# A change to a kernel

A Trainium2 kernel in raw Bass. Each change is traced through the code before it is run; then its result is given, and at the end why.

## The inputs

From the reference program:

~~~python
D_MODEL = 1024
BATCH = 1
SEQ = 512
DEPTH = 1
N_GROUPS = 4
GROUP_WIDTH = D_MODEL // N_GROUPS
HEAD_DIM = 64
GROUP_HEADS = GROUP_WIDTH // HEAD_DIM
CONV_CH = GROUP_WIDTH
CONV_WIDTH = 3
NSA_HEADS = GROUP_HEADS
CMP_LEN = 32
CMP_STRIDE = 16
SLC_LEN = 64
N_SLC = 16
WINDOW = 512
CMP_HIDDEN = GROUP_WIDTH
MLA_HEADS = GROUP_HEADS
Q_LORA = 3 * GROUP_WIDTH // 4
KV_LORA = GROUP_WIDTH // 2
NOPE_DIM = HEAD_DIM
ROPE_DIM = HEAD_DIM // 2
V_DIM = HEAD_DIM
ROPE_THETA = 10000.0
SB_HEADS = GROUP_HEADS
N_BUCKETS = 32
MAX_DISTANCE = 128
D_FF = 4 * D_MODEL
Q_BLOCK = 128
EPS = 1e-6
A_SIZES = [CONV_CH] * 3
NSA_SIZES = [NSA_HEADS * HEAD_DIM] + [HEAD_DIM] * 6 + [3 * NSA_HEADS]
MLA_SIZES = [Q_LORA, KV_LORA, ROPE_DIM]
SB_SIZES = [SB_HEADS * HEAD_DIM] * 3
IN_SIZES = A_SIZES + NSA_SIZES + MLA_SIZES + SB_SIZES
IN_COLS = sum(IN_SIZES)
f32 = jnp.float32
RET_HEADS = 4
RET_DK = 128
RET_DV = 256
RET_CHUNK = 128
GLA_HEADS = 4
GLA_DK = 128
GLA_DV = 256
GLA_RANK = 16
def setup_inputs(seed=0):
    out = dict(first_inputs(seed))
    for name, value in second_inputs(seed + 1).items():
        if name != "x":
            out[name + "_2"] = value
    return out
def setup_inputs(seed=0):
    import zlib
    import numpy as np
    out = dict(_drawn_inputs(seed))
    spreads = {}
    factors = {'conv_b': 3.803,
     'nsa_q_norm': 7.627,
     'nsa_k_norm': 7.966,
     'mla_q_a_norm': 5.567,
     'mla_kv_norm': 3.912,
     'mla_q_norm': 6.123,
     'mla_k_norm': 5.59,
     'norm2_w': 2.71,
     'ret_norm_w_2': 28.0,
     'ret_norm_b_2': 64.0,
     'gla_b_alpha_2': 13.322,
     'gla_norm_w_2': 27.656,
     'attn_sinks_2': 45.512,
     'rel_bias': 3.444,
     'out_norm_w': 3.502,
     'norm_mix_pre_2': 4.314,
     'norm_mix_post_2': 8.0,
     'norm_ffn_pre_2': 7.184,
     'norm_ffn_post_2': 8.0}
    for name, (base, spread) in spreads.items():
        noise = np.random.default_rng([zlib.crc32(name.encode()), seed]).standard_normal(out[name].shape)
        drawn = base * np.exp(spread * noise) if base else spread * noise
        out[name] = __import__('jax').numpy.asarray(drawn.astype(out[name].dtype))
    for name, factor in factors.items():
        out[name] = (out[name] * factor).astype(out[name].dtype)
    return out
~~~

## The kernel

This version passes the check below. Parts that the changes do not touch are left out, as marked.

~~~python
from contextlib import ExitStack
import numpy as np
import concourse.bass as bass
from concourse import mybir
ALU = mybir.AluOpType
ACT = mybir.ActivationFunctionType
F32 = mybir.dt.float32
F32R = mybir.dt.float32r
AX = mybir.AxisListType.X
P = 128
T = 512
N_TAB = 2 * T
NT = T // P
D = 1024
KD = D // P
# ... lines 16 to 20 left out
NH = 4
HD = 64
N_BUCKETS = 32
QKD = 96
F1 = 4 * D // P
HALF1 = F1 // 2
F2 = 2816 // P
HALF2 = F2 // 2
# ... lines 29 to 34 stand in the diff
    at = 0
# ... lines 36 to 44 left out
SWA_HEAD = [[(2 * (c // 4) + hf) * 4 + c % 4 for hf in range(2)] for c in range(8)]
IN_PARTS = ("cq", "n2", "pre", "fpre") + tuple(("ret", h) for h in range(1, 4)) + tuple(("gla", h) for h in range(4))
def plan():
    order, slots = [], {}
    def lin(name, kind, n_slots, *args):
        slots[name] = (sum(n for _, n in slots.values()), n_slots)
        order.append((kind, name) + args)
    def fm(name, src="h"):
        lin(name, "fm", 1, src)
    def together(names, src="h"):
# ... lines 55 to 60 left out
    def quarters(name, src="h"):
        def quarter(k):
            if k == 0:
                held.extend(together([name], src))
            order.append(held[0](k, k + 2))
            if k + 2 == KD:
                order.extend(held[1])
# ... lines 68 to 73 left out
    def attention(pairs, lags=(0, 1, 2, 3)):
# ... lines 75 to 82 left out
        for i, step in enumerate(main):
# ... lines 84 to 92 left out
        for step in filler[n:]:
            put(step)
    def put(step):
        if callable(step):
            step()
        else:
            order.append(step)
    def F(name, src="h"):
        return lambda: fm(name, src)
    def run(steps):
        for step in steps:
            put(step)
# ... lines 105 to 161 left out
    _, ends = together([("wout", c) for c in range(4)])
# ... lines 163 to 171 left out
    for step in [step for step in order if step[0] == "sb_scores"]:
        at = order.index(step)
# ... lines 174 to 178 left out
    def behind(step, moved):
        for m in moved:
            order.remove(m)
        at = order.index(step) + 1
# ... lines 183 to 186 left out
    behind(("att_norm", halves("mla", 1, 1)), [("att_norm", halves("mla", 1, 2))])
# ... lines 188 to 196 stand in the diff
            steps += whole(("br", b, m), "o")
# ... lines 198 to 232 left out
    for c, at in ((1, 0), (2, 3), (3, 5), (4, 8), (5, 10), (6, 13), (7, 15)):
# ... lines 234 to 264 left out
    _, ends = together([first, freed, kept, late])
# ... lines 266 to 272 left out
    for half in range(2):
# ... lines 274 to 280 left out
ORDER, SLOTS = plan()
N_SLOTS = sum(n for _, n in SLOTS.values())
WHOLE = [SLOTS[s[1]][0] for s in ORDER if s[0] == "cmp_up"]
EXTRA, FOURTH, LATE = SLOTS[("fg", 0, 0)][0], SLOTS[("wout", 3)][0], SLOTS[("fu", 0, 1)][0]
EARLY = {("wout2", 3): EXTRA, ("wout2", 5): LATE}
# ... lines 286 to 295 stand in the diff
HALVED = {name for step in ORDER if step[0] == "fmk" and step[-1] == "left" for name in step[1]}
LAST_USE = {}
for n, step in enumerate(ORDER):
    if step[0] in ("tm", "cmp_up") or step[0] == "fm" and step[1] not in TOGETHER:
        LAST_USE[SLOTS[step[1]][0]] = n
# ... lines 301 to 306 stand in the diff
SOFT_AHEAD, SOFT_LEAD = {}, 6
CONV_AT = {SLOTS[("ab", c)][0] + 2: c for c in range(2)}
LAST_MLA = max(n for n, step in enumerate(ORDER) if step[0] == "att_scores" and step[1][0][0] == "mla")
for n, step in enumerate(ORDER):
# ... lines 311 to 321 left out
U_WEIGHT = {"n1": "norm1", "n2": "norm2", "pre_u": "pre", "fpre": "fpre"}
SEMAPHORES = """x_in0 x_in1 x_in2 x_in3 x_back ones_set r_cols mask_in mixer_in kv_in ksw_in kr_in kr_turn kr_again mla_w zeros table_out sq_pe const_in wqb_in misc_in late_in alibi_in alibi_s bias_in y_out
# ... lines 324 to 330 stand in the diff
        self.at = {}
        self.n = {}
        self.sem = {}
    def did(self, name, *key, by=1):
        self.n[name] = self.n.get(name, 0) + by
        assert (name, key) not in self.at, (name, key)
        self.at[(name, key)] = self.n[name]
        return self.sem[name], by
    def after(self, name, *key):
        v = self.at.get((name, key)) or self.known.get((name, key))
        assert v or not self.known, (name, key)
        return self.sem[name], v or 1
# ... lines 343 to 346 left out
def _program(ctx, nc, a, known):
    C = Counts(known)
# ... lines 349 to 355 stand in the diff
    for b in range(8):
        for what in ("bank_full", "bank_free"):
            C.sem[f"{what}{b}"] = ctx.enter_context(nc.semaphore(f"{what}{b}"))
    def sb(name, shape, dt=F32):
        return ctx.enter_context(nc.sbuf_tensor(name, shape, dt))
    bank = [ctx.enter_context(nc.psum_tensor(f"bank{b}", [P, 512], F32)) for b in range(8)]
    x_sb = sb("x_sb", [P, KD, T])
    h_hi, h_lo = sb("h_hi", [P, KD, T], F32R), sb("h_lo", [P, KD, T], F32R)
    w_raw = sb("w_raw", [P, RAW, 1024])
    w_ring = [sb(name, [P, SPL, 1024], F32R) for name in ("w_hi_t", "w_lo_t")]
# ... lines 366 to 372 left out
    with nc.sbuf_tensor("sq_parts", [P, 3, T], F32R) as sq_r:
# ... lines 374 to 377 left out
    tmp = sb("tmp", [P, 2, T])
# ... lines 379 to 381 left out
    u2_lo05 = sb("u2_lo05", [P, 6, T], F32R)
    r_h = sb("r_h", [P, T])
    area = ExitStack()
    def sa(name, shape, dt=F32):
        return area.enter_context(nc.sbuf_tensor(name, shape, dt))
# ... lines 387 to 432 left out
    def sn(name, shape, dt=F32):
        return nsa.enter_context(nc.sbuf_tensor(name, shape, dt))
# ... lines 435 to 453 left out
    nsa.close()
    part.close()
# ... lines 456 to 464 stand in the diff
    sig = sa("sig", [P, 2, T])
    mixers = ExitStack()
    o_hl = [mixers.enter_context(nc.sbuf_tensor(n, [P, KD, T], F32R)) for n in ("o_hi", "o_lo")]
    inner = ExitStack()
    def si(name, shape, dt=F32):
        return inner.enter_context(nc.sbuf_tensor(name, shape, dt))
# ... lines 471 to 475 left out
    def sg(name, shape, dt=F32):
        return fp.enter_context(nc.sbuf_tensor(name, shape, dt))
# ... lines 478 to 503 left out
    mixers.enter_context(nc.sbuf_tensor("up to w_late", [P, KD, T], F32))
    w_late = mixers.enter_context(nc.sbuf_tensor("w_late", [P, 2, 1024], F32R))
    mixers.close()
    w_hi, w_lo = [[t[:, r] for r in range(SPL)] + [w_extra[:, n], w_fourth[:, n], w_late[:, n]] for n, t in enumerate(w_ring)]
# ... lines 508 to 511 left out
# ... lines 512 to 531 stand in the diff
    def ps(name):
        return bank[tenants[name][0]]
    slot_done = {}
# ... lines 535 to 569 left out
    for step in ORDER:
# ... lines 571 to 576 left out
    for step in ORDER:
# ... lines 578 to 584 left out
        if key in UNNORMED:
            return r_h[0:parts, 0:cols]
        return rstd_t[0:(P if key[0] == "mk" else parts), ring_at[key] % 3, 0:cols]
    def h_free(eng, key):
        last = None
        for step in ORDER[:ORDER.index(("u_half", key, 0, 0) if key == "fpre" else ("u", key, 0))]:
            if step[0] == "fm" and step[2] == "h":
# ... lines 592 to 598 stand in the diff
            eng.wait_ge(*evacuated(w[1]))
        elif w[0] == "ev":
            eng.wait_ge(*after(w[1], *w[2:]))
        else:
            eng.wait_ge(C.sem[f"x_in{w[1]}"], 16)
# ... lines 604 to 627 left out
        pb, lo = HD * hf, max(0, qt - 1)
# ... lines 629 to 656 left out
    SB_OFF = [0, 512, 896, 1152]
    sb_order = [(2 * s[1] + hf, s[2]) for s in ORDER if s[0] == "sb_scores" for hf in range(2)]
# ... lines 659 to 681 stand in the diff
            return pe.matmul(out, lhs, rhs, start=start, stop=stop, **kw)
        def mm3(out, wh, wl, xh, xl, start, stop, **kw):
            mm(out, wh, xh, start, False, **kw)
            mm(out, wh, xl, False, False, **kw)
            return mm(out, wl, xh, False, stop, **kw)
# ... lines 687 to 690 left out
        def slot_free(i, ins=None, name=None):
# ... lines 692 to 772 left out
        for step in ORDER:
# ... lines 774 to 890 left out
            elif stage == "tm":
# ... lines 892 to 898 left out
                for t in range(NT):
                    for kk in range(per):
                        k = s * per + kk
                        x_chunk_ready("h", name, k)
                        wsl = slice(kk * (1024 // per), kk * (1024 // per) + cols)
                        ts = slice(t * P, (t + 1) * P)
                        wh, wl = w_hi[RING[i]][:, wsl], w_lo[RING[i]][:, wsl]
# ... lines 906 to 911 left out
                if s == ns - 1:
# ... lines 913 to 918 stand in the diff
                hh, hl = hid1 if name[0] == "down1" else hid2
                nm = (name[0], name[1], o)
# ... lines 921 to 924 left out
                for k in range(nk):
                    g = o * nk + k
                    i = i0 + g // 8
# ... lines 928 to 934 stand in the diff
                    if k == nk - 1:
                        fill(nm, last)
# ... lines 937 to 1200 left out
                    fill(("last", c), mm(ps(("last", c))[:, 0:T // 2], ident[:], f_acc[:, c, halves_t[1]], False, True))
# ... lines 1202 to 1217 left out
    def _(act):
# ... lines 1219 to 1229 left out
        def chain(ins):
            ins.then_inc(C.sem["s_chain"], 1)
            C.n["s_chain"] = C.n.get("s_chain", 0) + 1
            act.wait_ge(C.sem["s_chain"], C.n["s_chain"])
# ... lines 1234 to 1269 left out
            act.activation(f_acc[:, KD - 1, halves_t[hf]], ps(last_f + (hf,))[:, 0:T // 2], ACT.Copy).then_inc(*did("last_c", hf))
# ... lines 1271 to 1286 left out
        def norm(key):
# ... lines 1288 to 1325 left out
            act.activation(rstd(key), ps(("ms", key))[0:rows, 0:cols], ACT.Ln, scale=scale,
                           bias=small[0:rows, e, 6:7]).then_inc(*release(("ms", key)))
# ... lines 1328 to 1331 left out
        def distance_bias(c):
# ... lines 1333 to 1345 stand in the diff
                key = step[1]
                act.wait_ge(*after("sq_v", key, len(norms[key][0]) - 1))
                act.activation(sum_high(key), sq_sum[:], ACT.Copy).then_inc(*did("sq_hi", key))
# ... lines 1349 to 1351 left out
                act.dma_start(a["table"][:, 0:N_TAB], tab).then_inc(C.sem["table_out"], 16)
# ... lines 1353 to 1407 left out
                    act.activation(sig[:, n % 2], ps(name)[:], ACT.Sigmoid).then_inc(*did("gate_s", name))
# ... lines 1409 to 1616 left out
                    act.activation(x_sb[:, c, halves_t[1]], ps(("last", c))[:, 0:T // 2], ACT.Copy).then_inc(*did("last_x", c))
# ... lines 1618 to 1629 left out
    def _(dve):
        def chain(ins):
            ins.then_inc(C.sem["v_chain"], 1)
            C.n["v_chain"] = C.n.get("v_chain", 0) + 1
            dve.wait_ge(C.sem["v_chain"], C.n["v_chain"])
        def own(name, *key):
            dve.wait_ge(*after(name, *key))
        def split(t, hi, lo, *event):
            chain(dve.tensor_copy(hi, t))
            dve.tensor_tensor(lo, t, hi.bitcast(F32), ALU.subtract).then_inc(*did(*event))
            own(*event)
        def squares(key, c):
            srcs, parts, cols, *_ = norms[key]
            if 0 < c < KD - (key not in IN_PARTS):
# ... lines 1644 to 1652 left out
                dve.tensor_tensor(sq_sum[0:parts, 0:cols], b[0] if c == 1 else sq_sum[0:parts, 0:cols], b[1],
                                  ALU.add).then_inc(*did("sq_v", key, c))
        def scaled(key, dst, src, w, parts=P):
            return dve.scalar_tensor_tensor(out=dst, in0=src, scalar=w, in1=rstd(key), op0=ALU.mult, op1=ALU.mult)
        def hidden_low(half, c):
            own("hid_s", ("up1", half, c))
# ... lines 1659 to 1664 stand in the diff
        dve.memset(ones[:], 1.0).then_inc(*did("ones_set"))
        chain(dve.memset(ones64[:], 0.0))
# ... lines 1667 to 1671 left out
        dve.wait_ge(*after("first_hi"))
        dve.tensor_tensor(w_lo[0][:, 512:1024], w_raw[:, 0, 512:1024], w_hi[0].bitcast(F32)[:, 512:1024],
                          ALU.subtract).then_inc(*did("first_lo"))
# ... lines 1675 to 1681 stand in the diff
                   .then_inc(*did("sq_lo", key))
# ... lines 1683 to 1855 left out
            elif stage == "tm" and step[2][0] == "rv":
# ... lines 1857 to 1859 left out
                for t in range(NT):
# ... lines 1861 to 1867 left out
                    ins.then_inc(*release((name, t)))
            elif stage == "tm":
                last_h = (step[2], NT - 1)
# ... lines 1871 to 1878 stand in the diff
                if name[0] == "down1" or name[1] == 1:
                    dst = x_sb[:, o] if name[0] == "down1" else f_acc[:, o]
                    if nm[0] == "down2":
                        dve.wait_ge(*evacuated(("down2", 0, o)))
                    dve.tensor_tensor(dst, ps(nm)[:], dst, ALU.add).then_inc(*release(nm))
                else:
                    dve.tensor_copy(f_acc[:, o], ps(nm)[:]).then_inc(*release(nm))
            elif stage == "cmp_x":
# ... lines 1887 to 1891 left out
                cols = slice(512 * kv, 512 * kv + 512)
                t = cmp_x[:, cols].rearrange("p (j n) -> p j n", n=32)
                chain(dve.memset(cmp_x[:, cols], 0.0))
                for half in range(2):
                    ins = dve.tensor_tensor(t[:, 8 * half:8 * half + 8, 0:N_CMP],
# ... lines 1897 to 1900 left out
            elif stage == "nsa_apply" and step[1] == "ksw":
                own("rstd", "ksw")
                rs = rstd("ksw")
                for dst, p0 in ((kw_d, HD), (ks_d, 0)):
                    ins = dve.scalar_tensor_tensor(out=dst[p0:p0 + HD], in0=ks_d[p0:p0 + HD], scalar=col("nsa_k", 1)[p0:p0 + HD],
# ... lines 1906 to 2170 left out
                dve.tensor_tensor(kf[:, h % 2], kf[:, h % 2], g_ed[:], ALU.mult).then_inc(*did("gla_v", "kd", h))
# ... lines 2172 to 2232 left out
    def _(pool):
# ... lines 2234 to 2246 left out
        def soft_parts(pair, kt):
            w = T - kt * P
            for h in (2 * pair, 2 * pair + 1):
                sp = sb_s[:, sb_order.index((h, kt)) % 2, 0:w]
                hi, lo = [half[:, h % 2, SB_OFF[kt]:SB_OFF[kt] + w] for half in (sb_hi, sb_lo)]
                pool.wait_ge(*evacuated(("z", h, kt)))
                if h >= 2 and kt == NT - 1:
                    pool.wait_ge(*full(("r", h - 2, 0)))
# ... lines 2255 to 2261 stand in the diff
                    soft_parts(*tile)
                conv(CONV_AT[i])
# ... lines 2264 to 2270 stand in the diff
                pool.wait_ge(*full(("br", 2, KD - 1)))
            elif i == FOURTH:
                pool.wait_ge(*full(("sc", ("mla", NH - 1, NT - 1))))
            elif i in BEHIND:
# ... lines 2275 to 2292 stand in the diff
                pool.wait_ge(*after("last_t", hf, c))
                pool.tensor_tensor(x_sb[:, c, side], x_sb[:, c, side], f_acc[:, c, side], ALU.add)\
                    .then_inc(*did("last_sum", hf, c))
    @block.sync
    def _(sp):
# ... lines 2298 to 2301 left out
        def bias_rows():
            sp.wait_ge(C.sem["table_out"], 16)
            t, row = a["table"].tensor, 640 + 1024
            for h in range(NH):
                first = h * row + T - CMP_LEN + 1 - CMP_STRIDE * (N_CMP - 1)
                sp.dma_start(cb_t[h * N_CMP:(h + 1) * N_CMP],
                             bass.AP(tensor=t, offset=first, ap=[[CMP_STRIDE, N_CMP], [1, T]])).then_inc(C.sem["bias_in"], 16)
# ... lines 2309 to 2315 stand in the diff
            loads.remove(moved)
            loads.insert(1 + next(n for n, step in enumerate(loads) if step[1] == ahead), moved)
# ... lines 2318 to 2324 stand in the diff
                    if i in WHOLE:
                        u = WHOLE.index(i)
                        if u >= NW:
                            sp.wait_ge(*slot_done[WHOLE[u - NW]])
# ... lines 2329 to 2340 stand in the diff
                    sp.dma_start(rb[p0:p0 + N_BUCKETS, :], a["rel_bias"]).then_inc(C.sem["misc_in"], 16)
            elif stage == "fm" and name == "cqr":
                for t, src in ((w2k[:], "w2k"), (w2v[:], "w2v"), (ident[:], "ident"), (flip4, "flip4"),
                               (rope_c[:], "rope_c"), (rope_s[:], "rope_s")):
                    sp.dma_start(t, a[src]).then_inc(C.sem["mixer_in"], 16)
# ... lines 2346 to 2421 left out
    blocks = w.reshape(nk, P, KD, P).transpose(2, 0, 1, 3).reshape(KD * nk, P, P)
    return blocks.reshape(-1, 8, P, P).transpose(0, 2, 1, 3).reshape(-1, P, 1024)
def _weights(v):
    w1 = v["w_in"][0]
    sizes = [256] * 3 + [256] + [64] * 6 + [12] + [192, 128, 32] + [256] * 3
    at = np.concatenate([[0], np.cumsum(sizes)])
# ... lines 2428 to 2431 left out
    slot = {"kvc": one(np.concatenate([kc, vc], 1)), "ksw": one(np.concatenate([ks, kw], 1)),
# ... lines 2433 to 2441 left out
    for c, s in enumerate(_fm(v["w_out"][0])):
        slot[("wout", c)] = s
    for half in range(2):
# ... lines 2445 to 2450 stand in the diff
    at = np.concatenate([[0], np.cumsum(sizes)])
    rq, rk, rv, rg, gq, gk, gv, gg, ga, sq, sk, sv, gate = [w2[:, at[i]:at[i + 1]] for i in range(len(sizes))]
# ... lines 2453 to 2462 left out
    pairs = [h for c in SWA_HEAD for h in c]
# ... lines 2464 to 2479 left out
    for half in range(2):
# ... lines 2481 to 2489 left out
    return np.concatenate([of(name, n) for name, (_, n) in SLOTS.items()])
def _params(v):
    f = v["x"].dtype
    cols = lambda w: np.pad(w, (0, -len(w) % P)).reshape(-1, P).T
# ... lines 2494 to 2507 left out
    return np.ascontiguousarray(np.concatenate(parts, axis=1).astype(f))
# ... lines 2509 to 2528 left out
    a["table"] = nc.dram_tensor("table", (NH, 640 + 1024), F32, kind="Internal").ap()
# ... lines 2530 to 2542 left out
~~~

## The check

Each version is built for the chip and then run in the instruction-level simulator with its race detector on. The run must end, and the outputs must be finite and agree with the reference within bounds. A version can fail by a data race, a semaphore race, a deadlock, NaN or inf, wrong values, a read of memory that it has not written, or a refusal by the build. The simulator fills memory that was never written with NaN and refuses most reads of bytes that still belong to an earlier tile.

## Change 1, to the kernel above

~~~diff
--- before.py
+++ after.py
@@ -29,6 +29,7 @@
 GC = 64
 NGC = T // GC
 RAW = 3
+N_ALONE = 8
 SPL = 3
 PCOL = {}
 def _columns():
@@ -188,9 +189,19 @@
     behind(("att_pv", halves("mla", 1, 0)), [("att_scores", halves("mla", 1, 3)), ("y_out", 0)])
     behind(("att_turn", halves("mla", 1, 1)), [("sq", ("y", 1), 0), ("sq", ("y", 1), 1)])
     for half in range(2):
-        for c in range(half == 0, HALF1):
+        alone = range(1, N_ALONE) if half == 0 else ()
+        for c in alone:
+            if c == N_ALONE - 1:
+                run([("st_pre", ("pair", 0, N_ALONE)), ("st_x",)])
             fm(("up1", half, c))
+            run([("st_" + what,) for what, at in (("norm", 2), ("sum", 3), ("split", 4)) if c == at])
+        if half == 0:
+            put(("st_x_rest",))
+        for c in range(N_ALONE * (half == 0), HALF1, 2):
+            lin(("pair", half, c), "pair", 2)
         down(("down1", half), HALF1, "pre")
+        if half == 0:
+            order.insert(len(order) - 1, ("st_pre", ("pair", 1, 0)))
     def branch(b, after_gates=(), whole=lambda name, src="h": [F(name, src)]):
         steps = whole(("gate", b, 0)) + whole(("gate", b, 1)) + list(after_gates)
         for m in range(KD):
@@ -286,10 +297,49 @@
 SPLIT = [i for i in range(N_SLOTS) if i not in WHOLE and i not in EARLY.values()]
 for name, early in EARLY.items():
     SPLIT.insert(SPLIT.index(SLOTS[name][0]), early)
-RINGED = [i for i in SPLIT if i not in (EXTRA, FOURTH, LATE)]
-RING = {i: n % SPL for n, i in enumerate(RINGED)}
+PAIRS = {SLOTS[step[1]][0]: step[1] for step in ORDER if step[0] == "pair"}
+PAIR_LIST = list(PAIRS.values())
+PHASES = {pre[1]: [p for p in PAIR_LIST if p[1] == pre[1][1]] for pre in ORDER if pre[0] == "st_pre"}
+PHASE_OF = {p: pre for pre, pairs in PHASES.items() for p in pairs}
+PAIRED = {(p[1], p[2] + e) for p in PAIR_LIST for e in range(2)}
+RING, BEHIND = {}, {}
+def place_weights():
+    on, at = [(0, None)] * (2 * SPL), 0
+    for n, i in enumerate(SPLIT):
+        if i in (EXTRA, FOURTH, LATE) or i - 1 in PAIRS:
+            continue
+        units = [(PAIRS[i], m) for m in range(7)] if i in PAIRS else [i]
+        size = 1 if i in PAIRS else 2
+        for m, unit in enumerate(units):
+            at = (at + at % size) % (2 * SPL)
+            before = max(on[at:at + size], key=lambda x: x[0])[1]
+            if before is not None:
+                BEHIND[unit] = before
+            RING[unit] = at // size
+            on[at:at + size] = [(8 * n + m + 1, unit)] * size
+            at = (at + size) % (2 * SPL)
+place_weights()
 RING[EXTRA], RING[FOURTH], RING[LATE] = SPL, SPL + 1, SPL + 2
-BEHIND = {i: RINGED[n - SPL] for n, i in enumerate(RINGED) if n >= SPL}
+RAW_AT, RAW_USE, RAW_BEHIND = {}, {}, {}
+def place_raw():
+    free, users = list(range(RAW)), [[] for _ in range(RAW + 1)]
+    for i in SPLIT:
+        paired = i in PAIRS or i - 1 in PAIRS
+        if paired and RAW not in free:
+            free.insert(0, RAW)
+        elif not paired and RAW in free:
+            free.remove(RAW)
+        b = free.pop(0)
+        free.append(b)
+        if users[b]:
+            RAW_BEHIND[i] = users[b][-1]
+        users[b].append(i)
+        RAW_AT[i], RAW_USE[i] = b, len(users[b])
+place_raw()
+PAIR_SLOT, done = {}, None
+for i in SPLIT:
+    done = PAIRS.get(i, done)
+    PAIR_SLOT[i] = done
 NW = 3
 TOGETHER = {name for step in ORDER if step[0] == "fmk" for name in step[1]}
 IN_PIECES = range(SLOTS["cqr"][0], SLOTS[("fu", 0, 1)][0] + 1)
@@ -301,6 +351,8 @@
     elif step[0] == "fmk" and step[4] == KD:
         for name in step[1]:
             LAST_USE[SLOTS[name][0]] = n
+    elif step[0] == "pair":
+        LAST_USE.update({(step[1], m): n for m in range(7)})
     elif step[0] == "down":
         for g in range(step[3] * step[2], (step[3] + 1) * step[2]):
             LAST_USE[SLOTS[step[1]][0] + g // 8] = n
@@ -324,7 +376,8 @@
 w_hi wa_hi w_lo slot_used v_chain s_chain sq_s sq_v rstd rstd_used ms_lo
 h_t h_hi hy_hi u_hi h_ready x_pool p_chain bias_v bcast_v gate_v nsa_v sq_hi sq_lo cmpx cmp_s cmp_v att_l att_n att_exp att_p att_tr att_done
 lora mla_k mla_q mla_rot sb_sp sb_r sb_lo sb_exp sb_a sb_pe conv_y y_ready p_conv hid_s hid x_ready ret_a ret_done sil
-o_ready o_hi m_ready gla_v gla_s gla_kd gla_st gla_a gla_done gla_t prod gate_s merged merged_hl q_s swa_neg swa_m swa_n swa_s swa_p swa_done ft lo_t table last_t last_x last_sum last_f last_r last_c first_hi first_lo""".split()
+o_ready o_hi m_ready gla_v gla_s gla_kd gla_st gla_a gla_done gla_t prod gate_s merged merged_hl q_s swa_neg swa_m swa_n swa_s swa_p swa_done ft lo_t table last_t last_x last_sum last_f last_r last_c first_hi first_lo
+st_h st_t st_xhi st_xlo st_s st_hi st_lo st_pe st_u2 st_q st_c22 hid_p""".split()
 class Counts:
     def __init__(self, known):
         self.known = known
@@ -349,7 +402,7 @@
     did, after = C.did, C.after
     for name in SEMAPHORES:
         C.sem[name] = ctx.enter_context(nc.semaphore(name))
-    for s in range(RAW):
+    for s in range(RAW + 1):
         C.sem[f"w_landed{s}"] = ctx.enter_context(nc.semaphore(f"w_landed{s}"))
     for s in range(NW):
         C.sem[f"u_landed{s}"] = ctx.enter_context(nc.semaphore(f"u_landed{s}"))
@@ -456,9 +509,14 @@
     w_fourth = sp_("w_fourth", [P, 2, 1024], F32R)
     part.close()
     area.close()
+    pairing = ExitStack()
+    x_norm, x_sums = [[pairing.enter_context(nc.sbuf_tensor(n, [P, k, T], F32)) for n, k in
+                       (("up to " + name, N_ALONE), (name, HALF1 - N_ALONE))][1] for name in ("x_norm", "x_sums")]
+    pairing.close()
     hid1 = [area.enter_context(nc.sbuf_tensor(n, [P, HALF1, T], F32R)) for n in ("hid1_hi", "hid1_lo")]
     r1 = sa("r1", [P, 2, T])
     u2_hi, u2_lo67 = sa("u2_hi", [P, KD, T], F32R), sa("u2_lo67", [P, 2, T], F32R)
+    w_more = sa("w_more", [P, 1024])
     u2_lo = [u2_lo05[:, c] for c in range(6)] + [u2_lo67[:, c] for c in range(2)]
     area.close()
     merged = sa("merged_t", [P, KD, T])
@@ -512,20 +570,57 @@
     inner.close()
     area.close()
     halves_t = [slice(0, T // 2), slice(T // 2, T)]
+    LEFT, RIGHT = halves_t
     last_f = ("down2", 1, KD - 1)
     chunks_of = lambda hi, lo: ([hi[:, c] for c in range(KD)], [lo[:, c] for c in range(KD)])
     lin_src = {"h": chunks_of(h_hi, h_lo), "o": chunks_of(*o_hl), "m": chunks_of(*m_hl)}
     u_of = {key: lin_src["h"] for key in UNNORMED}
     u_of["n2"] = u_of["pre_u"] = ([u2_hi[:, c] for c in range(KD)], u2_lo)
+    def raw(i):
+        return w_more[:] if RAW_AT[i] == RAW else w_raw[:, RAW_AT[i]]
+    def landed(i):
+        return C.sem[f"w_landed{RAW_AT[i]}"], 16 * RAW_USE[i]
+    def quarter(name, m):
+        at = RING[(name, m)]
+        half = slice(at % 2 * 512, at % 2 * 512 + 512)
+        return w_ring[0][:, at // 2, half], w_ring[1][:, at // 2, half]
+    Q_S2, Q_S1, Q_W11, Q_S3, Q_W12, Q_S4, Q_W22 = range(7)
+    Q_OF_S = {1: Q_S1, 2: Q_S2, 3: Q_S3, 4: Q_S4}
+    s_bank, s_free = {}, {}
+    def s_of(name, s):
+        return s_bank[(name[1], s)][:]
+    in_rows = lambda t: t.rearrange("p a (b n) -> p (a b) n", b=2)
+    t_hl = [[in_rows(t[:, 2 * n:2 * n + 2]) for n in range(4)] for t in (h_hi, h_lo)]
+    h_norm = x_norm
+    t_sum = [in_rows(x_sums[:, 2 * n:2 * n + 2]) for n in range(4)]
+    T1, T2, T3, T4 = range(4)
+    u2_t, q_t, p6_t = [tmp[:, n // 2, halves_t[n % 2]] for n in range(3)]
+    def x_quarter(k, which):
+        if which in (T1, T2, T3, T4):
+            return t_hl[0][which][:, k], t_hl[1][which][:, k]
+        c0, side = which
+        return u2_hi[:, c0 + k, side], u2_lo[c0 + k][:, side]
+    X11, X21, X22 = (0, LEFT), (4, LEFT), (4, RIGHT)
+    X_OF = {Q_S2: T2, Q_S1: T1, Q_W11: X11, Q_S3: T3, Q_W12: X21, Q_S4: X22, Q_W22: T4}
+    BANK_OF = {Q_S2: "b", Q_S1: "c", Q_W11: "a", Q_S3: "d", Q_W12: "a", Q_S4: "c", Q_W22: "d"}
+    def pair_before(name):
+        n = PAIR_LIST.index(name)
+        return PAIR_LIST[n - 1] if n else None
+    def r1_free(eng, name, e):
+        old = pair_before(name)
+        if old is not None:
+            eng.wait_ge(*after("hid_p", old[1], old[2] + e))
+        else:
+            eng.wait_ge(*after("hid", "down1", 0, N_ALONE - 2 + e))
     def col(name, c=0, n=1, parts=P):
         return par[0:parts, PCOL[name] + c:PCOL[name] + c + n]
     tenants = {}
-    n_tenants = [0] * 8
+    n_tenants, n_full = [0] * 8, [0] * 8
     def full(name):
-        b, k = tenants[name]
+        b, _, k = tenants[name]
         return C.sem[f"bank_full{b}"], k + 1
     def evacuated(name):
-        b, k = tenants[name]
+        b, k, _ = tenants[name]
         return C.sem[f"bank_free{b}"], k + 1
     def release(name):
         return C.sem[f"bank_free{tenants[name][0]}"], 1
@@ -592,7 +687,11 @@
                 last = step[1]
             elif step[0] == "tm":
                 last = (step[2], NT - 1)
-        if last is not None:
+            elif step[0] == "pair":
+                last = step[1]
+        if last in PAIR_LIST:
+            eng.wait_ge(*after("st_pe", last, 6))
+        elif last is not None:
             eng.wait_ge(*full(last))
     def wait_src(eng, w):
         if w[0] == "bank":
@@ -659,23 +758,26 @@
     block = ctx.enter_context(nc.Block())
     @block.tensor
     def _(pe):
-        filled = list(range(8))
+        filled, summed = list(range(8)), {}
         def take(name):
             b = filled.pop(0)
             if n_tenants[b]:
                 pe.wait_ge(C.sem[f"bank_free{b}"], n_tenants[b])
-            tenants[name] = (b, n_tenants[b])
+            if b in summed:
+                pe.wait_ge(*summed.pop(b))
+            tenants[name] = (b, n_tenants[b], n_full[b])
             n_tenants[b] += 1
             return bank[b]
         def fill(name, ins, keep=False):
             b = tenants[name][0]
             ins.then_inc(C.sem[f"bank_full{b}"], 1)
+            n_full[b] += 1
             if not keep:
                 filled.append(b)
         def take_over(name, old):
             b = tenants[old][0]
             pe.wait_ge(C.sem[f"bank_free{b}"], n_tenants[b])
-            tenants[name] = (b, n_tenants[b])
+            tenants[name] = (b, n_tenants[b], n_full[b])
             n_tenants[b] += 1
             return bank[b]
         def mm(out, lhs, rhs, start, stop, **kw):
@@ -913,6 +1015,38 @@
                     slot_free(i, name=(name, NT - 1))
                 else:
                     slot_free(i, last)
+            elif stage == "st_pre":
+                for k in range(1, 5):
+                    b = filled.pop(0)
+                    s_bank[(step[1][1], k)] = bank[b]
+                    s_free[(step[1][1], k)] = (C.sem[f"bank_free{b}"], n_tenants[b]), b
+            elif stage == "pair":
+                name = step[1]
+                for m in range(7):
+                    x, spot = X_OF[m], (name, BANK_OF[m])
+                    out = (take(spot) if m < 4 else ps(spot))[:, 0:T // 2]
+                    pe.wait_ge(*after("st_lo" if m in (Q_S1, Q_S2, Q_S3, Q_S4) else "w_lo", name, m))
+                    if m == Q_W12:
+                        pe.wait_ge(*after("st_u2", name))
+                    elif m == Q_S4:
+                        pe.wait_ge(*after("st_q", name))
+                    elif m == Q_W22:
+                        pe.wait_ge(*after("st_c22", name))
+                    if name == PAIR_LIST[0]:
+                        pe.wait_ge(*after("st_xlo", x[0] and 1 + (x[1] == RIGHT) if isinstance(x, tuple) else ("t", x)))
+                    wh, wl = quarter(name, m)
+                    for k in range(4):
+                        wsl = slice(k * P, (k + 1) * P)
+                        xh, xl = x_quarter(k, x)
+                        last = mm3(out, wh[:, wsl], wl[:, wsl], xh, xl, k == 0 and m < 4, k == 3, skip_group_check=True)
+                    last.then_inc(*did("st_pe", name, m))
+                    slot_done[(name, m)] = after("st_pe", name, m)
+                filled.extend(tenants[(name, b)][0] for b in "bcad")
+                if name == PHASES[PHASE_OF[name]][-1]:
+                    for k in range(1, 5):
+                        b = s_free[(name[1], k)][1]
+                        summed[b] = after("st_lo", name, Q_S4)
+                        filled.append(b)
             elif stage == "down":
                 _, name, nk, o = step
                 i0 = SLOTS[name][0]
@@ -928,7 +1062,10 @@
                     if g % 8 == 0:
                         slot_ready(i)
                     if o == 0:
-                        pe.wait_ge(*after("hid", name[0], name[1], k))
+                        if name[0] == "down1" and (name[1], k) in PAIRED:
+                            pe.wait_ge(*after("hid_p", name[1], k))
+                        else:
+                            pe.wait_ge(*after("hid", name[0], name[1], k))
                     wsl = slice(g % 8 * P, g % 8 * P + P)
                     last = mm3(out[:], w_hi[RING[i]][:, wsl], w_lo[RING[i]][:, wsl], hh[:, k], hl[:, k],
                                k == 0, k == nk - 1)
@@ -1333,13 +1470,64 @@
             for k in (2 * c, 2 * c + 1):
                 act.activation(alibi[:, k], alibi[:, 15], ACT.Copy, scale=float(SWA_SLOPE[SWA_HEAD[c][k % 2]]))\
                    .then_inc(*did("alibi_s", k))
+        def sum_hi(name, s):
+            m = Q_OF_S[s]
+            act.wait_ge(*after("st_s", name, s))
+            act.wait_ge(*slot_done[BEHIND[(name, m)]])
+            act.activation(quarter(name, m)[0], s_of(name, s), ACT.Copy).then_inc(*did("st_hi", name, m))
+        def pair_left(name):
+            r1_free(act, name, 0)
+            act.wait_ge(*after("st_pe", name, Q_W12))
+            act.activation(r1[:, 0, LEFT], ps((name, "a"))[:, 0:T // 2], ACT.Relu).then_inc(*release((name, "a")))
+            act.wait_ge(*evacuated((name, "c")))
+            chain(act.activation(r1[:, 0, RIGHT], r1[:, 0, RIGHT], ACT.Relu))
+            act.wait_ge(*evacuated((name, "a")))
+            chain(act.activation(r1[:, 0], r1[:, 0], ACT.Square))
+            act.activation(hid1[0][:, name[2]], r1[:, 0], ACT.Copy).then_inc(*did("hid_s", ("up1", name[1], name[2])))
+        def pair_right(name):
+            act.wait_ge(*evacuated((name, "d")))
+            chain(act.activation(r1[:, 1], r1[:, 1], ACT.Relu))
+            chain(act.activation(r1[:, 1], r1[:, 1], ACT.Square))
+            act.activation(hid1[0][:, name[2] + 1], r1[:, 1], ACT.Copy)\
+               .then_inc(*did("hid_s", ("up1", name[1], name[2] + 1)))
+        def pair_p6(name):
+            old = pair_before(name)
+            if old is not None:
+                act.wait_ge(*after("st_u2", old))
+            act.wait_ge(*after("st_pe", name, Q_S2))
+            act.activation(p6_t, ps((name, "b"))[:, 0:T // 2], ACT.Copy).then_inc(*release((name, "b")))
+        def pair_phase(pairs):
+            sum_hi(pairs[0], 4)
+            for old, new in zip(pairs, pairs[1:]):
+                pair_p6(old)
+                sum_hi(new, 2)
+                sum_hi(new, 1)
+                sum_hi(new, 3)
+                pair_left(old)
+                sum_hi(new, 4)
+                pair_right(old)
+            pair_p6(pairs[-1])
+            pair_left(pairs[-1])
+            pair_right(pairs[-1])
         for at, step in enumerate(ORDER):
             stage = step[0]
             for i in HI_AT.get(at, ()):
-                n = SPLIT.index(i)
-                act.wait_ge(C.sem[f"w_landed{n % RAW}"], 16 * (n // RAW + 1))
+                act.wait_ge(*landed(i))
                 act.wait_ge(*slot_done[BEHIND[i]])
-                act.activation(w_hi[RING[i]], w_raw[:, n % RAW], ACT.Copy).then_inc(*did("wa_hi", i))
+                act.activation(w_hi[RING[i]], raw(i), ACT.Copy).then_inc(*did("wa_hi", i))
+            if stage == "st_split":
+                for t in (T1, T2, T3, T4):
+                    act.wait_ge(*after("st_t", t))
+                    act.activation(t_hl[0][t], t_sum[t], ACT.Copy).then_inc(*did("st_xhi", ("t", t)))
+            elif stage == "st_x":
+                act.wait_ge(*full(("up1", 0, N_ALONE - 1)))
+                for n, (c0, side) in enumerate((X11, X21, X22)):
+                    act.activation(u2_hi[:, c0:c0 + 4, side], h_norm[:, c0:c0 + 4, side], ACT.Copy).then_inc(*did("st_xhi", n))
+            elif stage == "st_pre":
+                for s in (2, 1, 3):
+                    sum_hi(step[1], s)
+            elif stage == "pair" and PHASES[PHASE_OF[step[1]]][0] == step[1]:
+                pair_phase(PHASES[PHASE_OF[step[1]]])
             if stage == "norm":
                 norm(step[1])
             elif stage == "sq_parts":
@@ -1659,6 +1847,85 @@
             dve.tensor_tensor(hid1[1][:, c], r1[:, (half * HALF1 + c) % 2], hid1[0][:, c].bitcast(F32), ALU.subtract)\
                .then_inc(*did("hid", "down1", half, c))
             own("hid", "down1", half, c)
+        def sums(name, ss):
+            b = SLOTS[name][0]
+            w11, w12 = raw(b + 1)[:, 0:512], raw(b + 1)[:, 512:1024]
+            w21, w22 = raw(b)[:, 0:512], raw(b)[:, 512:1024]
+            for s in ss:
+                if s == 1:
+                    dve.wait_ge(*landed(b))
+                elif s == 2:
+                    dve.wait_ge(*landed(b + 1))
+                    own("st_s", name, 1)
+                elif s == 3:
+                    own("st_s", name, 2)
+                if name in PHASES:
+                    value = s_free[(name[1], s)][0]
+                    if value[1]:
+                        dve.wait_ge(*value)
+                to = s_of(name, s)
+                if s == 1:
+                    ins = dve.tensor_tensor(to, w21, w22, ALU.add)
+                elif s == 2:
+                    ins = dve.tensor_tensor(to, s_of(name, 1), w11, ALU.subtract)
+                elif s == 3:
+                    ins = dve.tensor_tensor(to, w22, s_of(name, 2), ALU.subtract)
+                else:
+                    ins = dve.tensor_tensor(to, w12, s_of(name, 2), ALU.subtract)
+                ins.then_inc(*did("st_s", name, s))
+        def sum_lo(name, s):
+            m = Q_OF_S[s]
+            own("st_hi", name, m)
+            hi, lo = quarter(name, m)
+            dve.tensor_tensor(lo, s_of(name, s), hi.bitcast(F32), ALU.subtract).then_inc(*did("st_lo", name, m))
+        def pair_bank(name, b):
+            return ps((name, b))[:, 0:T // 2]
+        def pair_inner(name):
+            dve.wait_ge(*after("st_pe", name, Q_W11))
+            dve.wait_ge(*evacuated((name, "b")))
+            dve.tensor_tensor(u2_t, pair_bank(name, "a"), p6_t, ALU.add).then_inc(*did("st_u2", name))
+            own("st_u2", name)
+            dve.tensor_tensor(q_t, u2_t, pair_bank(name, "c"), ALU.add).then_inc(*did("st_q", name))
+        def pair_c22(name):
+            r1_free(dve, name, 1)
+            dve.wait_ge(*after("st_pe", name, Q_S3))
+            own("st_q", name)
+            dve.tensor_tensor(r1[:, 1, RIGHT], q_t, pair_bank(name, "d"), ALU.add).then_inc(*did("st_c22", name))
+        def pair_c12(name):
+            r1_free(dve, name, 0)
+            dve.wait_ge(*after("st_pe", name, Q_S4))
+            dve.tensor_tensor(r1[:, 0, RIGHT], u2_t, pair_bank(name, "c"), ALU.add).then_inc(*release((name, "c")))
+        def pair_c21(name):
+            dve.wait_ge(*after("st_pe", name, Q_W22))
+            dve.tensor_tensor(r1[:, 1, LEFT], u2_t, pair_bank(name, "d"), ALU.add).then_inc(*release((name, "d")))
+            dve.wait_ge(*evacuated((name, "d")))
+        def pair_phase(pairs):
+            if pairs[0] == PAIR_LIST[0]:
+                hidden_low(0, N_ALONE - 1)
+            sum_lo(pairs[0], 4)
+            for old, new in zip(pairs, pairs[1:]):
+                sums(new, (1, 2, 3))
+                sum_lo(new, 2)
+                pair_inner(old)
+                sum_lo(new, 1)
+                sums(new, (4,))
+                pair_c22(old)
+                sum_lo(new, 3)
+                pair_c12(old)
+                pair_c21(old)
+                sum_lo(new, 4)
+            pair_inner(pairs[-1])
+            pair_c22(pairs[-1])
+            pair_c12(pairs[-1])
+            pair_c21(pairs[-1])
+        def x_lo(n):
+            c0, side = (X11, X21, X22)[n]
+            own("st_xhi", n)
+            blocks = [(0, 4, u2_lo05[:, 0:4])] if c0 == 0 else [(4, 6, u2_lo05[:, 4:6]), (6, 8, u2_lo67[:])]
+            for k0, k1, lo in blocks:
+                ins = dve.tensor_tensor(lo[:, :, side], h_norm[:, k0:k1, side], u2_hi[:, k0:k1, side].bitcast(F32),
+                                        ALU.subtract)
+            ins.then_inc(*did("st_xlo", n))
         for i, v in enumerate(EPS_VAL):
             ins = dve.memset(small[:, i, 6:7], v)
         ins.then_inc(*did("table", "eps"))
@@ -1675,7 +1942,33 @@
         last_h = None
         for step in ORDER:
             stage = step[0]
-            if stage == "sq_parts":
+            if stage == "st_norm":
+                for c in range(KD):
+                    scaled("n2", h_norm[:, c], x_sb[:, c], col("norm2", c)).then_inc(*did("st_h", c))
+            elif stage == "st_sum":
+                own("st_h", KD - 1)
+                x11, x12, x21, x22 = [h_norm[:, c0:c0 + 4, side] for c0 in (0, 4) for side in (LEFT, RIGHT)]
+                for t, a0, a1 in ((T1, x12, x11), (T3, x22, x12), (T2, x22, t_sum[T1]), (T4, x21, t_sum[T2])):
+                    if t in (T2, T4):
+                        own("st_t", {T2: T1, T4: T2}[t])
+                    dve.tensor_tensor(t_sum[t], a0, a1, ALU.subtract).then_inc(*did("st_t", t))
+            elif stage == "st_split":
+                for t in (T1, T2, T3, T4):
+                    own("st_xhi", ("t", t))
+                    dve.tensor_tensor(t_hl[1][t], t_sum[t], t_hl[0][t].bitcast(F32), ALU.subtract).then_inc(*did("st_xlo", ("t", t)))
+            elif stage == "st_pre":
+                sums(step[1], (1, 2, 3, 4))
+                for s in (2, 1, 3):
+                    sum_lo(step[1], s)
+            elif stage == "st_x":
+                x_lo(0)
+            elif stage == "st_x_rest":
+                x_lo(1)
+                x_lo(2)
+            elif stage == "pair":
+                if PHASES[PHASE_OF[step[1]]][0] == step[1]:
+                    pair_phase(PHASES[PHASE_OF[step[1]]])
+            elif stage == "sq_parts":
                 key = step[1]
                 own("sq_hi", key)
                 dve.tensor_tensor(sq_r[:, 2], sq_sum[:], sum_high(key).bitcast(F32), ALU.subtract)\
@@ -1871,8 +2164,6 @@
             elif stage == "down":
                 _, name, nk, o = step
                 nm = (name[0], name[1], o)
-                if nm[0] == "down1" and o == 0:
-                    hidden_low(name[1], HALF1 - 1)
                 if name[0] == "down2" and o == KD - 1:
                     continue
                 dve.wait_ge(*full(nm))
@@ -2255,7 +2546,41 @@
                 pool.tensor_scalar(hi, sp, 1.0, 0.0, ALU.mult, ALU.add).then_inc(*did("sb_sp", h, kt))
                 pool.wait_ge(*after("sb_sp", h, kt))
                 pool.tensor_tensor(lo, sp, hi.bitcast(F32), ALU.subtract).then_inc(*did("sb_lo", h, kt))
+        def raw_quarter(name, m):
+            b = SLOTS[name][0]
+            i, c0 = {Q_W11: (b + 1, 0), Q_W12: (b + 1, 512), Q_W22: (b, 512)}[m]
+            src = raw(i)[:, c0:c0 + 512]
+            hi, lo = quarter(name, m)
+            pool.wait_ge(*landed(i))
+            pool.wait_ge(*slot_done[BEHIND[(name, m)]])
+            pool.tensor_scalar(hi, src, 1.0, 0.0, ALU.mult, ALU.add).then_inc(*did("w_hi", name, m))
+            pool.wait_ge(*after("w_hi", name, m))
+            for k in range(0, 512, 256):
+                ins = pool.tensor_tensor(lo[:, k:k + 256], src[:, k:k + 256], hi.bitcast(F32)[:, k:k + 256], ALU.subtract)
+            ins.then_inc(*did("w_lo", name, m))
+        def hidden_low(name, e):
+            c = name[2] + e
+            pool.wait_ge(*after("hid_s", ("up1", name[1], c)))
+            for k in range(0, T, 256):
+                ins = pool.tensor_tensor(hid1[1][:, c, k:k + 256], r1[:, e, k:k + 256],
+                                         hid1[0][:, c, k:k + 256].bitcast(F32), ALU.subtract)
+            ins.then_inc(*did("hid_p", name[1], c))
+        since = 0
         for n, i in enumerate(SPLIT):
+            if i in PAIRS:
+                name = PAIRS[i]
+                old = None if name in PHASES else pair_before(name)
+                raw_quarter(name, Q_W11)
+                raw_quarter(name, Q_W12)
+                if old is not None:
+                    hidden_low(old, 0)
+                raw_quarter(name, Q_W22)
+                if old is not None:
+                    hidden_low(old, 1)
+                since = 0
+                continue
+            if i - 1 in PAIRS:
+                continue
             tiles = SOFT_AHEAD.get(i, [])
             if i in CONV_AT:
                 for tile in tiles[:1]:
@@ -2264,7 +2589,7 @@
                 tiles = tiles[1:]
             for tile in tiles:
                 soft_parts(*tile)
-            pool.wait_ge(C.sem[f"w_landed{n % RAW}"], 16 * (n // RAW + 1))
+            pool.wait_ge(*landed(i))
             if i == EXTRA:
                 pool.wait_ge(*full(("swa_o", KD - 1)))
             elif i == LATE:
@@ -2275,18 +2600,21 @@
                 pool.wait_ge(*slot_done[BEHIND[i]])
             if i == SLOTS[("fg", 0, 2)][0]:
                 pool.wait_ge(*after("h_ready", "fpre", KD - 1))
-            hi, lo, raw = w_hi[RING[i]], w_lo[RING[i]], w_raw[:, n % RAW]
+            hi, lo, src = w_hi[RING[i]], w_lo[RING[i]], raw(i)
             if i in ACT_HI:
                 pool.wait_ge(*after("wa_hi", i))
             else:
                 cols = 512 if n == 0 else 1024
-                pool.tensor_scalar(hi[:, 0:cols], raw[:, 0:cols], 1.0, 0.0, ALU.mult, ALU.add).then_inc(*did("w_hi", i))
+                pool.tensor_scalar(hi[:, 0:cols], src[:, 0:cols], 1.0, 0.0, ALU.mult, ALU.add).then_inc(*did("w_hi", i))
                 pool.wait_ge(*after("w_hi", i))
             size = 256 if n == 0 or i in IN_PIECES else 1024
             for k in range(0, cols if n == 0 else 1024, size):
                 piece = slice(k, k + size)
-                ins = pool.tensor_tensor(lo[:, piece], raw[:, piece], hi.bitcast(F32)[:, piece], ALU.subtract)
+                ins = pool.tensor_tensor(lo[:, piece], src[:, piece], hi.bitcast(F32)[:, piece], ALU.subtract)
             ins.then_inc(*did("w_lo", i))
+            since += 1
+            if n and PAIR_SLOT[i] is not None and since in (2, 3):
+                hidden_low(PAIR_SLOT[i], since - 2)
         for hf, chunks in enumerate((range(KD - 2), range(N_PE, KD - 1))):
             side = halves_t[hf]
             for c in chunks:
@@ -2309,7 +2637,7 @@
             for h in range(NH):
                 sp.dma_start(toep[:, h], bass.AP(tensor=t, offset=h * row + T - P + 1, ap=[[1, P], [1, T]]))\
                   .then_inc(C.sem["bias_in"], 16)
-        loads = [step for step in ORDER if step[0] in ("fm", "tm", "cmp_up", "out_end", "down")]
+        loads = [step for step in ORDER if step[0] in ("fm", "tm", "cmp_up", "out_end", "down", "pair")]
         for slot, ahead in ((("cmp", 0, 3), "sq1"), (("cmp", 1, 0), ("cmp", 0, 3)), (("cmp", 1, 1), "sk0"),
                             (("cmp", 1, 2), "sk1"), (("cmp", 1, 3), ("v1", "s", 0))):
             moved = next(step for step in loads if step[1] == slot)
@@ -2318,7 +2646,7 @@
         for step in loads:
             stage = step[0]
             name = step[1]
-            if stage in ("fm", "tm", "cmp_up", "out_end") or (stage == "down" and step[3] == 0):
+            if stage in ("fm", "tm", "cmp_up", "out_end", "pair") or (stage == "down" and step[3] == 0):
                 first, count = SLOTS[name]
                 early = [EARLY[name]] if name in EARLY else []
                 for i in early + [i for i in range(first, first + count) if i not in EARLY.values()]:
@@ -2329,12 +2657,19 @@
                         sp.dma_start(u_raw[u % NW], a["w"][i]).then_inc(C.sem[f"u_landed{u % NW}"], 16)
                         continue
                     n = SPLIT.index(i)
-                    if n >= RAW:
-                        sp.wait_ge(*after("w_lo", SPLIT[n - RAW]))
+                    old = RAW_BEHIND.get(i)
+                    if old in PAIRS:
+                        sp.wait_ge(*after("st_s", PAIRS[old], 3))
+                        sp.wait_ge(*after("w_lo", PAIRS[old], Q_W22))
+                    elif old is not None and old - 1 in PAIRS:
+                        sp.wait_ge(*after("st_s", PAIRS[old - 1], 4))
+                        sp.wait_ge(*after("w_lo", PAIRS[old - 1], Q_W12))
+                    elif old is not None:
+                        sp.wait_ge(*after("w_lo", old))
                     if n == RAW:
                         sp.wait_ge(*after("first_lo"))
                     if n >= FIRST_LOADS:
-                        sp.dma_start(w_raw[:, n % RAW], a["w"][i]).then_inc(C.sem[f"w_landed{n % RAW}"], 16)
+                        sp.dma_start(raw(i), a["w"][i]).then_inc(landed(i)[0], 16)
             if stage == "fm" and name == "cq0":
                 for p0, c0 in ((0, 0), (HD, T)):
                     sp.dma_start(onehot[p0:p0 + N_BUCKETS + 1], a["onehot"][:, c0:c0 + T]).then_inc(C.sem["misc_in"], 16)
@@ -2445,6 +2780,8 @@
         for c in range(HALF1):
             g = half * HALF1 + c
             slot[("up1", half, c)] = one(v["ffn_w1"][0][:, g * P:(g + 1) * P])
+            if ("pair", half, c - 1) in SLOTS:
+                slot[("pair", half, c - 1)] = np.stack([slot[("up1", half, c)], slot[("up1", half, c - 1)]])
         slot[("down1", half)] = _down(v["ffn_w2"][0][half * HALF1 * P:(half + 1) * HALF1 * P])
     w2 = v["w_in_2"][0]
     sizes = [512, 512, 1024, 1024, 512, 512, 1024, 1024, 16, 1024, 256, 256, 3072]
~~~

### Trace

1. The hunks in order.
 - `N_ALONE = 8`. The plan keeps `up1` chunks 1–7 of half 0 and makes pairs (0,8..14) and (1,0..14): 4 + 8 pairs of two slots.
 - `place_weights` gives the ring 6 half units; `place_raw` adds raw buffer 3.
 - `LAST_USE` gets `(pair, m)` keys; 12 event semaphores and `w_landed3` are added.
 - `x_norm`, `x_sums`, `w_more` in `area`. Tenants carry a separate full count. `h_free` learns pairs.
 - PE: `st_pre` takes four banks; `pair` makes seven products on banks b, c, a, d.
 - ACT, DVE: sums, splits and combinations. The `hidden_low` before `down1` leaves DVE. Pool: quarters and hidden low parts. SP: new load waits. Host: stacked weights.

2. Algebra. `sums` gives S1=w21+w22, S2=S1-w11, S3=w22-S2=w11-w21, S4=w12-S2. `st_sum` gives T1=x12-x11, T3=x22-x12, T2=x22-T1, T4=x21-T2. Bank a holds w11·x11, then adds w12·x21, which is C11. u2 = P1+P6; q = u2+P5; C22 = q+P7; C12 = u2+(P5+S4·x22); C21 = u2+(P7+w22·T4). With T4 of this sign the last one is an addition, as written. The stack puts chunk c+1 in raw(b) and chunk c in raw(b+1), matching w21/w22 and w11/w12.

3. Does a late product spoil an early reading? Bank a: DVE reads P1 in `pair_inner`, and W12 waits for `st_u2`. Bank c: S4 waits for `st_q`. Bank d: W22 waits for `st_c22`. The start flag is `k == 0 and m < 4`, so m=4..6 accumulate onto set written-bits, as the Trainium skill's PSUM page describes. Closed.

4. Where do `x_norm` and `x_sums` lie? 8·2048 = 16384 B is skipped, then 16384 B are used: `x_norm` is 16–32 KiB, which is `hid1_hi` chunks 8–15, and `x_sums` is 48–64 KiB, which is `hid1_lo` chunks 8–15. Chunks 1–7 do not touch them. The first overwrite is ACT's `hid1[0][:, 8]`, after `evacuated((name, "c"))`. That needs PE's S4, which waited for `st_xlo` 2, the last read of `h_norm`. Safe.

5. May u2 be overwritten under `up1` 7? `st_x` waits for `full(("up1", 0, N_ALONE - 1))`. ACT reaches it before waiting for chunk 7's evacuation, but PE's bank for chunk 7 is an older one. Of eight banks `st_pre` pops the oldest four, and the fifth oldest was evacuated before. The placement of `HI_AT` is left out, so an ACT-made high half for chunk 7 cannot be checked there.

6. Ring. A pair takes 7 units of 6: (new,0) is behind (old,1), (new,3) behind (old,4), (new,4) behind (old,5), (new,5) behind (old,6), and (new,6) behind (new,0). The first pair has m0, m1 behind `up1` 5, m2, m3 behind 6, and m4, m5 behind 7. Four pairs use 28 units, 28 mod 6 = 4; eight use 56, mod 6 = 2; both are even, so whole slots stay aligned. After pair (0,14), down slots 0, 1, 2 are behind m2, m4, m6, the later of each two.

7. Can the middle trip deadlock? DVE `sums(new, 1..3)` needs loads held only by the pair two before. ACT `sum_hi(new, 3)` waits for (old,4), which waits for `st_u2(old)`; DVE reaches that after `sum_lo(new, 2)`, fed by ACT's earlier copy. `pair_left(old)` waits for C12; DVE reaches it after `sum_lo(new, 3)`, already fed. Pool's W22(new) waits for PE m0 of new, whose S2 is ready and whose bank b was released by `pair_p6(old)`. `hidden_low(prev, 1)` comes after W22(old), which needs PE (old,0), so `r1_free(dve, old, 1)` is met. No cycle appears.

8. Half 1's `st_pre`, before the last queued step of half 0's `down`. If that is down 7, S3 (m3) is behind down slot 14, which down 7 uses. Does DVE block PE there? After seven downs the free list is s4,p1,p2,p3,p4,s1,s2,s3; `st_pre` pops four, and down 7 takes p4, evacuated long before. PE finishes without DVE. s4 still has an entry in `summed`, but its last DVE access is covered by DVE's later `own("st_u2", name)` in `pair_inner`, and ACT's read is ordered by `own("st_hi", ...)`. The other three wait for `bank_free`.

9. r1 and tmp. The first pair waits for `hid` 6 and 7, which lie in r1[0] and r1[1]; DVE calls `hidden_low(0, 7)` itself. p6 is rewritten only after `st_u2(old)`. Chained reads use `own`, `evacuated` or `chain`.

10. The tail after pair (0,14): `since` becomes 2 at down slot 1 and 3 at slot 2, giving `hid_p` 14 and 15. Slot 2 waits only for m6. Down 0 needs slots 0 and 1 and those events. The removed DVE call covered chunk 15, which Pool now does.

11. Raw buffers. raw(b) serves S1, S3, W22, and SP waits for `st_s` 3 and `w_lo` W22; raw(b+1) serves S2, S4, W11, W12, and SP waits for `st_s` 4 and `w_lo` W12. The first load into `w_more` has no wait of its own. It follows on SP the load of `up1` 7, which waits for `w_lo` of `up1` 4 and, through it, for PE's end of `up1` 1. By then the first mixers' tiles are consumed.

12. PSUM banks shared by engines. After `st_s` 2, ACT copies bank s2 while DVE reads s2 for S3, with nothing ordering the two reads. The PSUM page of the Trainium skill says that two readers on one bank and quadrant collide on silicon. Bytes are not in conflict, since both are reads. Whether the simulator's detector reports read against read is not shown. S4's later read in `pair_phase` is behind `own("st_hi")`; in `st_pre` it is not.

13. Counts. Pairs raise `n_tenants` by one per bank with one release each (a and b by ACT, c and d by DVE) and leave `n_full` alone, so `full` stays right. No operand goes to GpSimd from PSUM, and each DVE sum has at most one PSUM input.

14. Forecast: every dependency on printed lines is ordered, and the values follow the seven-product scheme. The riskiest new access is the overlay of `x_norm` on `hid1_hi`, closed by `st_xlo` and `evacuated((name, "c"))`. What remains is the read-read overlap on s2 and the unseen `HI_AT` lines. A pass is the likelier end.

Verdict before the run: it passes the check (chance of passing: 70 in 100).

### Result

The version failed with a data race.

~~~text
PsumBankConflict: PSUM bank conflict (core 0): DVE READ(bank5) and the earlier Activation READ(bank5) both use PSUM bank 5, partitions 0-31, and nothing orders them: the earlier instruction is Activation instruction #303 and engine DVE is only synchronized with Activation instructions through #300.
Prior Instruction I-10809 : ACT Activation wait:S[bank_full2]>=24 out=[dt.float32r@w_hi_t_set:[[3072, 128], [1, 512]]] in=[dt.float32@bank5_set:[[512, 128], [1, 512]], 0, 1, 0] func=ActivationFunctionType.Copy  update:S[st_hi]++1
Current Instruction I-13236 : DVE TensorTensor wait:S[bank_free1]>=26 out=[dt.float32@bank1_set:[[512, 128], [1, 512]]] in=[dt.float32@w_more_set+512:[[1024, 128], [1, 512]], dt.float32@bank5_set:[[512, 128], [1, 512]]] op=AluOpType.subtract  update:S[st_s]++1
~~~

## Trying a fix

Step 12 found this: I-10809 is ACT's `sum_hi(name, 2)` copy, reading bank5; I-13236 is DVE's S3, writing bank1 and reading `w_more` and bank5. DVE is ordered only through ACT #300, not #303. S3, hence the later S4, must follow `st_hi` of `Q_S2`.

~~~diff
--- before.py
+++ after.py
@@ -1860,4 +1860,5 @@
                 elif s == 3:
                     own("st_s", name, 2)
+                    own("st_hi", name, Q_S2)
                 if name in PHASES:
                     value = s_free[(name[1], s)][0]
~~~

S3 now starts after ACT's copy of S2, and S4 follows S3 on DVE. The copy of S1 already follows `st_s` 2, and S3 and S4 banks are reread only in `sum_lo`. DVE waited for the same `st_hi` before leaving the sums anyway, and ACT's copy needs neither S3 nor S4, so no cycle appears. No count or space changes. A second race hidden behind this one, perhaps at left-out lines, is the main risk. Chance of passing: 76 in 100.

The patched version failed with a data race.

~~~text
RaceCondition: Single-core race (core 0)
WRITE(bank7) without proper synchronization with prior op READ(bank7) which is DVE instruction #512, but this WRITE is only synchronized with DVE instructions through #510.
Prior Instruction I-13405 : DVE TensorTensor wait:S[st_hi]>=18 out=[dt.float32r@w_lo_t_set+512:[[3072, 128], [1, 512]]] in=[dt.float32@bank7_set:[[512, 128], [1, 512]], dt.float32@w_hi_t_set+512:[[3072, 128], [1, 512]]] op=AluOpType.subtract  update:S[st_lo]++1
Current Instruction I-13413 : DVE TensorTensor wait:S[w_landed0]>=336 out=[dt.float32@bank7_set:[[512, 128], [1, 512]]] in=[dt.float32@w_raw_set:[[3072, 128], [1, 512]], dt.float32@w_raw_set+512:[[3072, 128], [1, 512]]] op=AluOpType.add  update:S[st_s]++1
~~~

### A second try, on top of the first

The first fault is gone; it hid another. `st_hi` counts four per pair: 16 for half 0, then S2 and S1 of `("pair", 1, 0)`. So I-13405, waiting for 18, is that pair's `sum_lo` 1, DVE #512, reading bank7. I-13413 is S1 of `("pair", 1, 2)`, overwriting bank7. Between them `sum_lo` 3 and 4 wait only for ACT copies, and `landed` covers no DVE read, so DVE is synchronized only through #510. In half 0, `hidden_low(0, N_ALONE - 1)` ends with a suitable `own`; in later turns `pair_c21` waits for `evacuated`. The change's S1 branch lacks its own wait. It must wait for the preceding pair's last `st_lo`, `Q_S4`; S2 to S4 follow through `st_s`.

~~~diff
--- before.py
+++ after.py
@@ -1854,4 +1854,6 @@
             for s in ss:
                 if s == 1:
+                    if name not in PHASES:
+                        own("st_lo", pair_before(name), Q_S4)
                     dve.wait_ge(*landed(b))
                 elif s == 2:
~~~

`st_lo` of `Q_S4` is DVE's latest increment of that semaphore when S1 comes, so the wait covers every earlier read of the four sum banks, and no uncounted increment is under way. It depends only on work already issued, so it adds no cycle. S2 waits for S1 and S3 for S2, which covers the other banks. Space and counts stay. The risk is another race later in half 1 or at left-out lines. Chance of passing: 77 in 100.

The patched version passed the check.

The run confirms that both messages are gone and that no deadlock follows; it was not on a chip. The patch cures both faults. It gives up the overlap of S3 with ACT's copy of S2. In later turns `pair_c21` already orders S1 after the earlier read of its bank; the new wait also covers `sum_lo` 4, which follows `pair_c21`. The second try says that S1 "must wait" for `Q_S4`, but the `st_lo` of `Q_S1` already covers the reported read of bank7. The first try says that DVE waited "before leaving the sums anyway"; `own("st_hi", name, m)` stood in `sum_lo`, after S3.

## Why change 1 failed

Two engines may not use one PSUM bank and quadrant unordered, reads against reads included; the Trainium skill's "PSUM — Partial Sum Buffer" reports wrong data from it on trn2, so the first pair could give wrong data on a chip. The second rule is the detector's: a DVE overwrite needs a wait or an explicit drain that covers DVE's own earlier read. Whether a chip would err there is not shown. Before the change no S sums lay in PSUM.

The trace in hindsight. Step 12 found the first pair, then set it aside because "Bytes are not in conflict" and because the detector's treatment of two reads "is not shown". Unchanged bytes do not matter under the collision rule that the step itself names, so the pair was a fault before the run. That the check reports it too is shown only by the message.

Step 14's "every dependency on printed lines is ordered" contradicts step 12. Step 13 checked operands, counts and one PSUM input per instruction, none of which separates two engines.

The second fault was also in printed lines. Step 9 asked about "Chained reads", but not about DVE overwriting a sum bank that DVE had read. Only the first turn of half 1 is exposed, because half 0 starts with `hidden_low(0, N_ALONE - 1)` and later turns follow `pair_c21`. A check of an ordinary middle turn misses that edge.

Step 7's finding of no cycle agrees with the run of the patched version, which ended.

To carry over. When an intermediate in PSUM is read by ScalarE and is also an operand of later VectorE instructions, check that the two reads are ordered, not only that each follows the write. Unordered accesses by two engines to one bank and quadrant are a fault even when both only read, and even in different columns. Then check each overwrite against the same engine's earlier reads, in the first turn of every phase as well as in a middle one.
